# A change to a kernel

A Trainium2 kernel in raw Bass. Each change is traced through the code before it is run; then its result is given, and at the end why.

## The inputs

From the reference program:

~~~python
D_MODEL = 1024
BATCH = 1
SEQ = 256
DEPTH = 1
HEAD_DIM = 64
NSA_HEADS = 8
NSA_GROUPS = 2
NSA_REP = NSA_HEADS // NSA_GROUPS
CMP_BLOCK = 32
CMP_STRIDE = 16
CMP_HIDDEN = 256
SEL_BLOCK = 64
SEL_TOPK = 16
NSA_WINDOW = 512
NSA_QBLOCK = 128
SWA_HEADS = 8
SWA_KV_HEADS = 2
SWA_REP = SWA_HEADS // SWA_KV_HEADS
SWA_WINDOW = 128
SWA_QBLOCK = 128
D_FF = 4 * D_MODEL
NUM_BUCKETS = 32
MAX_DISTANCE = 1024
N_BIAS_HEADS = NSA_HEADS + SWA_HEADS
RMS_EPS = 1e-6
NSA_Q_DIM = NSA_HEADS * HEAD_DIM
NSA_KV_DIM = NSA_GROUPS * HEAD_DIM
SWA_Q_DIM = SWA_HEADS * HEAD_DIM
SWA_KV_DIM = SWA_KV_HEADS * HEAD_DIM
IN_SIZES = (NSA_Q_DIM,) + (NSA_KV_DIM,) * 6 + (3 * NSA_HEADS, SWA_Q_DIM, SWA_KV_DIM, SWA_KV_DIM, D_MODEL, D_MODEL)
IN_DIM = int(sum(IN_SIZES))
IN_OFFSETS = tuple(int(o) for o in np.cumsum(IN_SIZES)[:-1])
DEPTH_2 = 2
N_A_LAYERS = DEPTH_2 // 2
N_B_LAYERS = DEPTH_2 - N_A_LAYERS
POOL_WINDOWS = (2, 4, 8, 16)
N_POOL_GROUPS = len(POOL_WINDOWS)
HEAD_DIM_2 = 128
def setup_inputs(seed=0):
    out = dict(first_inputs(seed))
    for name, value in second_inputs(seed + 1).items():
        if name != "x":
            out[name + "_2"] = value
    return out
def setup_inputs(seed=0):
    import zlib
    import numpy as np
    out = dict(_drawn_inputs(seed))
    spreads = {}
    factors = {'attn_sinks': 6.858, 'kv_norm_2': 4.908, 'k_norm_2': 8.0, 'q_norm_2': 8.0}
    for name, (base, spread) in spreads.items():
        noise = np.random.default_rng([zlib.crc32(name.encode()), seed]).standard_normal(out[name].shape)
        drawn = base * np.exp(spread * noise) if base else spread * noise
        out[name] = jnp.asarray(drawn.astype(out[name].dtype))
    for name, factor in factors.items():
        out[name] = (out[name] * factor).astype(out[name].dtype)
    return out
~~~

## The kernel

This version passes the check below. Parts that the changes do not touch are left out, as marked.

~~~python
from contextlib import ExitStack
import math
import numpy as np
import concourse.bass as bass
from concourse import mybir
F32 = mybir.dt.float32
F32R = mybir.dt.float32r
ALU = mybir.AluOpType
ACT = mybir.ActivationFunctionType
AX = mybir.AxisListType
P = 128
T = 256
D = 1024
KT = D // P
HD = 64
# ... lines 16 to 19 left out
SLOT = 2048
# ... lines 21 to 23 left out
NMOD = 20
# ... lines 25 to 31 left out
for _n, _w in STAGES:
# ... lines 33 to 62 left out
for _n in ("mlp", "ffn0", "ffn1", "ffn2"):
    for _m in list(range(2, 32, 2)) + [31]:
        JOBS_AT[START[_n] + _m] = next(_jobs)
PIECES = []
WINDOW = {}
PIECES_AT = {}
PAIR_SUMMED = {}
def _piece(mod, half, b, col):
    pair = next(p for p, mods in enumerate(PAIR_MODS) if mod in mods)
# ... lines 72 to 82 stand in the diff
                        (("ffn2", 6), ((11, 1, 7, 0),)),
                        (("ffn2", 8), ((12, None, 7, 0),)),
                        ((6, 0), ((13, None, 7, 0),)),
                        ((6, 1), ((15, None, 6, 0), (14, 0, 4, 0), (14, 1, 5, 0))),
                        (("wq", 2), ((16, None, 7, 0),))):
    _r = range(len(PIECES), len(PIECES) + len(_pieces))
# ... lines 89 to 92 left out
    else:
        WINDOW[_where] = _r
BIAS_COPIES = 32
VEC = {"mix_pre": 0, "mix_post": 8, "mlp_pre": 16, "mlp_post": 24, "norm_g": 32, "pool_scale": 80,
       "kv_norm": 88, "c": 96, "k_norm": 104, "q_norm": 105}
# ... lines 98 to 104 stand in the diff
NCST = _at
def shape_constants():
    c = np.zeros((P, NCST), np.float32)
    def put(name, a):
        lo, hi = CST[name]
        c[:, lo:hi] = a.reshape(P, hi - lo)
    q = np.arange(P)[:, None]
    put("ident", np.eye(P, dtype=np.float32))
    put("ones", np.ones((P, P), np.float32))
    put("swap", np.eye(P, dtype=np.float32)[:, (np.arange(P) + 64) % P])
    second = np.where(P + q - np.arange(T)[None] >= 0, 0.0, NEG)
    put("causal", second.astype(np.float32))
    inv = (10000.0 ** (-(np.arange(0, P, 2) / float(P)))).astype(np.float32)
    ang = np.arange(T, dtype=np.float32)[:, None] * inv[None, :]
    cos, sin = np.cos(ang).T, np.sin(ang).T
    put("cos", np.concatenate([cos, cos], 0))
    put("sin", np.concatenate([-sin, sin], 0))
    end = np.arange(NCMP) * 16 + 31
    m = np.full((P, 2, 16), NEG, np.float32)
# ... lines 124 to 131 stand in the diff
    large = 16 + (np.log(df / np.float32(16)) / np.float32(math.log(64)) * np.float32(16)).astype(np.int32)
    bucket = np.where(d < 16, d, np.minimum(large, 31))
    onehot = (bucket[None] == np.arange(32)[:, None]).astype(np.float32)
# ... lines 135 to 147 stand in the diff
        def sem(name):
            return ctx.enter_context(nc.semaphore(name))
        raw = sb("raw", [P, 3, SLOT])
        whi = sb("whi", [P, 3, SLOT], F32R)
        wlo = sb("wlo", [P, 3, SLOT], F32R)
        ada = sb("ada", [P, 2, SLOT])
        acc = sb("acc", [P, 3, SLOT])
        xt = sb("xt", [P, 2, D])
        full = sb("full", [P, KT, T])
        uhi = sb("uhi", [P, KT, T], F32R)
        ulo = sb("ulo", [P, KT, T], F32R)
        cst = sb("cst", [P, NCST])
        wide = sb("wide", [P, 4096])
        arena = sb("arena", [P, 5504])
# ... lines 162 to 165 left out
        mods = sb("mods", [P, NMOD, KT])
        scal = sb("scal", [P, 8, KT])
        st = sb("st", [P, 2, 8])
# ... lines 169 to 173 left out
        wg = sb("wg", [P, KT, 24])
        posx = sb("posx", [P, 2, 16])
        h1 = sb("h1", [P, 2, 2, 32])
        kcT = sb("kcT", [P, 16])
        cmpS = sb("cmpS", [P, 3, 16])
        bank = [ctx.enter_context(nc.psum_tensor(f"bank{i}", [P, 512], F32)) for i in range(8)]
# ... lines 180 to 186 stand in the diff
            v = buf[:, a:a + n]
            if len(dims) == 2:
                return v.rearrange("p (a b) -> p a b", a=dims[0])
            if len(dims) == 3:
                return v.rearrange("p (a b c) -> p a b c", a=dims[0], b=dims[1])
            return v
# ... lines 193 to 207 left out
        onehot = mix[0:32, 512:896]
# ... lines 209 to 216 left out
        mix_t = cols(mix, 0, 2, D)
        wide_t = cols(wide, 0, 2, D)
        def xs_of(e):
            return mix_t if e else wide_t
        act_g = cols(mix, 0, 2, 256)
        hf2 = cols(mix, 512, 2, 256)
        hf5 = cols(mix, 0, 2, 512)
        full2 = cols(mix, 0, KT, T)
# ... lines 225 to 232 stand in the diff
        tmp2 = cols(arena, 2048, KT, T)
        hroot = [cols(arena, 0, KT, T), cols(mix, 0, KT, T)]
        loaded = [sem(f"loaded{i}") for i in range(3)]
# ... lines 236 to 244 left out
        f_ready = sem("f_ready")
        f_root = sem("f_root")
        hi_done = sem("hi_done")
        lo_done = sem("lo_done")
        pe_done = sem("pe_done")
# ... lines 250 to 256 stand in the diff
        vec_done = sem("vec_done")
        late_done = sem("late_done")
        c_ready = sem("c_ready")
        x_ready = sem("x_ready")
        u0_ready = sem("u0_ready")
        u_turned = sem("u_turned")
        u_full = sem("u_full")
        u_hi = sem("u_hi")
        u_lo = sem("u_lo")
# ... lines 266 to 310 left out
        y_lo = sem("y_lo")
        g_act = sem("g_act")
        h_full = sem("h_full")
# ... lines 314 to 321 stand in the diff
        r_root = sem("r_root")
        r_swap = sem("r_swap")
        r_done = sem("r_done")
# ... lines 325 to 328 left out
        def v8(buf, n):
            return buf[:, ring(n), :].rearrange("p (k c) -> p k c", k=8)
# ... lines 331 to 378 left out
        def hidden_bank(name, i, t):
            return bank[t] if i == 0 and name != "ffn2" else bank[4 + t]
        F_END = {1: START["mlp"], 2: START["ffn0"], 3: START["pool"], 4: START["ffn1"], 5: START["kv"],
                 6: START["wq"], 7: START["ffn3"], 8: N_SLOTS}
        F_ROW = {1: 1, 2: 2, 3: 0, 4: 1, 5: 2, 6: 1, 7: 2, 8: 0}
# ... lines 384 to 394 stand in the diff
        def _(sp):
            def slot(n, view, src):
                if before(n):
                    sp.wait_ge(lo_done, before(n))
                sp.dma_start(view(raw, n), src).then_inc(loaded[ring(n)], 16)
                if n in JOBS_AT:
                    job(JOBS_AT[n])
            def job(j):
                pair, k = j // KT, j % KT
                rows = slice(k * P, k * P + P)
                if pair == 5:
                    src = A["ada_w_2"][:, rows, 8 * D:9 * D].rearrange("l p c -> p l c")
                elif pair == 4:
                    src = A["kv_ada_w_2"][rows, :].rearrange("p (a c) -> p a c", a=2)
                else:
                    layer, at = (0, pair) if pair < 4 else (1, pair - 6)
                    src = A["ada_w_2"][layer, rows, 2 * at * D:2 * (at + 1) * D].rearrange("p (a c) -> p a c", a=2)
                if j >= 2:
                    sp.wait_ge(ada_used, j - 1)
                sp.dma_start(ada[:, j % 2, :].rearrange("p (a c) -> p a c", a=2), src).then_inc(ada_loaded[j % 2], 16)
# ... lines 415 to 417 left out
            sp.dma_start(ident, cst_dram[:, 0:P]).then_inc(cst_in, 16)
            for t in range(2):
                sp.dma_start(xt[:, t, :], A["x"][0, t * P:(t + 1) * P, :]).then_inc(x_in[t], 16)
            for n in range(8):
# ... lines 422 to 426 left out
                if n == 2:
                    sp.dma_start(cst[:, P:CST["cos"][0]], cst_dram[:, P:CST["cos"][0]]).then_inc(cst_rest, 16)
# ... lines 429 to 435 left out
            def up(n):
# ... lines 437 to 439 left out
                sp.wait_ge(lo_done, before(s))
# ... lines 441 to 497 left out
            for t in range(2):
                for c in range(2):
                    sp.wait_ge(x_ready, 28 + 2 * t + c + 1)
                    sp.dma_start(out[0, t * P:(t + 1) * P, 512 * c:512 * c + 512],
                                 xt[:, t, 512 * c:512 * c + 512]).then_inc(out_dma, 16)
            sp.wait_ge(out_dma, 64)
        @block.gpsimd
        def _(pool):
            for dst, src in late_loads():
                pool.dma_start(dst, src).then_inc(late_in, 16)
            nc.gpsimd.memset(hsplit[:, 960:1060].bitcast(F32), 0.0).then_inc(parts_clear, 1)
            pool.wait_ge(bvec_done, 1)
            pool.dma_start(bias_dram.rearrange("q h c -> h q c"),
                           bvec.unsqueeze(1).to_broadcast([16, BIAS_COPIES, 384])).then_inc(bvec_out, 16)
            pool.wait_ge(in_taken, 3)
            for g in range(2):
                src = kvr[g * HD:(g + 1) * HD]
                pool.dma_start(kvx[0:HD, :, g, :], src).then_inc(kvx_in, 16)
                pool.dma_start(kvx[HD:P, :, g, 0:T - 1], src[:, :, 1:T]).then_inc(kvx_in, 16)
            pool.wait_ge(bvec_out, 16)
            def toeplitz(dst, h, count):
                for q in range(0, P, BIAS_COPIES):
                    src = bass.AP(bias_dram.tensor, 127 - q + 384 * h,
                                  [[16 * 384 - 1, BIAS_COPIES], [384, count], [1, T]])
                    pool.dma_start(dst[q:q + BIAS_COPIES], src).then_inc(bias_in, 16)
# ... lines 523 to 527 left out
            def row(key, at, src):
                pool.dma_start(crow[at], src.partition_broadcast(P)).then_inc(row_in[key], 16)
            def ada_row(key, at, m):
                row(key, at, A["ada_b_2"][m // 9, (m % 9) * D:(m % 9 + 1) * D])
            pool.wait_ge(s_max, NU)
            pool.wait_ge(s_pv, NU)
            pool.wait_ge(bias_in, 48 * (P // BIAS_COPIES))
            row("mix_post", 1, A["norm_mix_post"][0])
# ... lines 536 to 543 stand in the diff
            ada_row("c8", 2, 8)
            pool.wait_ge(x_ready, 12)
            ada_row("c17", 0, 17)
            pool.wait_ge(x_ready, 16)
            ada_row("c11", 1, 11)
            pool.wait_ge(x_ready, 20)
            ada_row("c14", 2, 14)
        @block.tensor
        def _(pe):
            def mm3(o, sh, sl, mh, ml, start, stop, skip=False):
                nc.tensor.matmul(o, sh, mh, start=start, stop=False, skip_group_check=skip)
                nc.tensor.matmul(o, sh, ml, start=False, stop=False, skip_group_check=skip)
                return nc.tensor.matmul(o, sl, mh, start=False, stop=stop, skip_group_check=skip)
            def tokens(t):
                return slice(t * P, (t + 1) * P)
# ... lines 559 to 561 left out
            def partition_sum(r):
                pair, which, mod, half, at, col = PIECES[r]
                pe.wait_ge(ada_used, KT * (pair + 1))
# ... lines 565 to 571 left out
                else:
                    ins = nc.tensor.matmul(bank[at][:], ones, a[:, 512 * half:512 * half + 512], start=True, stop=True)
                ins.then_inc(ada_sum, 1)
            def piece(n):
                if n in PIECES_AT:
                    pe.wait_ge(mods_done, PIECES_AT[n])
# ... lines 578 to 591 stand in the diff
                    ins.then_inc(u_turned, 1)
            def keep_busy(count, o):
                for _ in range(count):
                    nc.tensor.transpose(o[:, 0:P], ident, ident)
            def first_chunk(n, e, o):
# ... lines 597 to 603 stand in the diff
                        pe.wait_ge(lo_done, n + q + 1)
                        pe.wait_ge(u_lo, 4 * e + 2 * t + q + 1)
                        for k in range(4):
                            ins = u_part(o[t][:], n + q, 4 * q + k, k, t, q == 0 and k == 0, q == 1 and k == 3)
                        if t == 1:
                            ins.then_inc(pe_done, 1)
# ... lines 610 to 613 left out
            def u_slot(n, q, o):
                pe.wait_ge(lo_done, n + 1)
# ... lines 616 to 618 left out
                ins.then_inc(pe_done, 1)
# ... lines 620 to 637 left out
            def down_wait(n, p):
                pe.wait_ge(lo_done, n + 1)
# ... lines 640 to 644 left out
            def down(n, p, first=False):
                down_wait(n, p)
                down_half(n, p, 0, first)
                down_half(n, p, 1, first).then_inc(pe_done, 1)
                piece(n)
            def down_last(n, p):
                down_wait(n, p)
                for t in range(2):
                    for c in range(2):
                        down_part(n, p, t, c, False, True).then_inc(pe_done if t and c else f_ready, 1)
# ... lines 655 to 659 left out
            nc.tensor.transpose(bank[7][:, 384:392], vrows[0:8, 0, :], ident[0:8, 0:8]).then_inc(mix_pre_t, 1)
# ... lines 661 to 675 left out
            def q_half(n, q, banks):
                pe.wait_ge(lo_done, n + 1)
                wh, wl = v4(whi, n), v4(wlo, n)
                for t in range(4):
                    o = banks[t // 2][:, (t % 2) * T:(t % 2 + 1) * T]
                    for k in range(4):
                        kk = 4 * q + k
# ... lines 683 to 820 left out
            def half(h):
# ... lines 822 to 866 left out
            for q in range(4):
# ... lines 868 to 870 left out
                for t in range(2):
                    if q == 0 and t == 1:
                        pe.wait_ge(y_taken, 3)
                    for c in range(2):
                        ins = out_part(n, 2 * q, t, c, bank[0:4], q == 0, q == 3)
                        if q == 3 and not (t and c):
                            ins.then_inc(f_ready, 1)
                ins.then_inc(pe_done, 1)
# ... lines 879 to 901 left out
            def ffn(name, e):
# ... lines 903 to 930 left out
                down_half(n, p0 + i - 1, 0, False)
                turn_h(p0 + i, c0 + i, hf2, 0)
                down_half(n, p0 + i - 1, 1, False).then_inc(pe_done, 1)
# ... lines 934 to 956 stand in the diff
                    pe.wait_ge(r_copy, 8 * r + 2 * b + 2)
                    nc.tensor.matmul(bank[b][:, :], ones, hroot[r][:, 2 * b:2 * b + 2, :], start=True,
                                     stop=True).then_inc(r_ss, 1)
            def swap_halves(r):
                for b in range(4):
                    pe.wait_ge(r_root, 4 * r + b + 1)
                    src = q2 if r else tmp2
                    nc.tensor.matmul(bank[b][:, :], const("swap"), src[:, 2 * b:2 * b + 2, :], start=True,
                                     stop=True).then_inc(r_swap, 1)
# ... lines 966 to 980 left out
            pe.wait_ge(x_ready, 24)
            keep_busy(8, bank[3])
            turn_u(6, 1)
            pe.wait_ge(u_lo, 26)
# ... lines 985 to 992 left out
            pe.wait_ge(mods_done, len(PIECES))
# ... lines 994 to 997 left out
            for q in range(4):
                n = START["wo"] + q
                pe.wait_ge(lo_done, n + 1)
                pe.wait_ge(o_lo, 4 + q + 1)
                for t in range(2):
                    for c in range(2):
                        ins = out_part(n, 2 * q, t, c, bank[4:8], q == 0, q == 3)
                        if q == 3 and not (t and c):
                            ins.then_inc(f_ready, 1)
                ins.then_inc(pe_done, 1)
            ffn("ffn3", 7)
        @block.scalar
        def _(act):
            own = [0]
            def link(ins):
                own[0] += 1
                ins.then_inc(act_own, 1)
                act.wait_ge(act_own, own[0])
            def conv(n):
                if n >= N_SLOTS:
                    return
                act.wait_ge(loaded[ring(n)], filled(n))
                if before(n):
                    act.wait_ge(pe_done, before(n))
                if n in QUERY_SLOTS:
                    for g in range(2):
                        ins = nc.scalar.activation(paired(whi, n, g), grouped(raw, n, g), ACT.Copy)
                else:
                    ins = nc.scalar.activation(whi[:, ring(n), :], raw[:, ring(n), :], ACT.Copy)
                ins.then_inc(hi_done, 1)
# ... lines 1028 to 1030 left out
            def square(src, junk, t, at):
                return nc.scalar.activation(junk, src, ACT.Square, accum_out=cell(t, at))
            def root(t, at):
                link(nc.scalar.activation(cell(t, at + 2), cell(t, at), ACT.Identity, bias=eps[:], scale=1.0 / D))
                link(nc.scalar.activation(cell(t, at + 3), cell(t, at + 1), ACT.Ln, bias=cell(t, at + 2), scale=1.0 / D))
                return nc.scalar.activation(cell(t, at + 3), cell(t, at + 3), ACT.Exp, scale=-0.5)
            def half_of(buf, t, c):
                return buf[:, t, 512 * c:512 * c + 512]
            def norm(v, t, parts=(0, 1)):
                for c in parts:
                    if v:
                        act.wait_ge(x_ready, 4 * (v - 1) + 2 * t + c + 1)
                    link(square(half_of(xt, t, c), half_of(xs_of(v), t, c), t, c))
                if 1 not in parts:
                    return
                link(root(t, 0))
                for c in range(2):
                    nc.scalar.activation(half_of(xs_of(v), t, c), half_of(xt, t, c), ACT.Copy,
                                         scale=cell(t, 3)).then_inc(u0_ready, 1)
            def post(v):
                for t in range(2):
                    for c in range(2):
                        wait_f(act, v, t, c)
                        link(square(f_bank(v, t, c)[:], half_of(mix_t, t, c), t, 4 + c))
# ... lines 1055 to 1061 stand in the diff
            def turn(v, n, normed=False, silu=False):
                conv(n + 1)
                if normed:
                    post(v)
                norm(v, 0)
                norm(v, 1, parts=(0,))
# ... lines 1068 to 1073 left out
            for n, (dst, src) in enumerate(const_loads()):
                act.dma_start(dst, src).then_inc(consts_in if n else mix_pre_in, 16)
# ... lines 1076 to 1081 left out
            nc.scalar.activation(st[:, :, 3], st[:, :, 3], ACT.Exp, scale=-0.5).then_inc(root0, 1)
# ... lines 1083 to 1089 left out
            def entries_hi(a):
                act.wait_ge(blk_full, a + 1)
                nc.scalar.activation(bpart_hi, blk[:, a, :], ACT.Copy).then_inc(blk_hi, 1)
            for n in range(8):
                act.wait_ge(pe_done, {0: 2, 3: 5}.get(n, n + 1))
# ... lines 1095 to 1111 left out
            def take_gates(chunk, func, b):
                act.wait_ge(pe_done, G + 2 * chunk + 2)
# ... lines 1114 to 1195 left out
            def y_high(c):
                for q in (2 * c, 2 * c + 1):
                    act.wait_ge(y_turned, q + 1)
                    nc.scalar.activation(uhi[:, 2 * q:2 * q + 2, :], bank[4 + q][:], ACT.Copy).then_inc(y_hi, 1)
            act.wait_ge(pe_done, UP + 4)
# ... lines 1201 to 1208 left out
            def h_high(p):
                act.wait_ge(h_turned, p + 1)
                if p >= 2:
                    act.wait_ge(pe_done, PIECE_SLOT[p - 2] + 1)
                nc.scalar.activation(hb(p)[0], bank[6][:], ACT.Copy).then_inc(h_hi, 1)
            def take_hidden(i):
                act.wait_ge(pe_done, START["mlp"] + MLP_AT["g", i, 1] + 1)
# ... lines 1216 to 1231 left out
            def ffn(name):
                b, p0, c0 = START[name], PIECE0[name], CHUNK0[name]
                for at, (kind, i, q) in enumerate(FFN_ORDER[:-2]):
                    if (kind, q) == ("g", 0) and i > 0:
                        h_high(p0 + i - 1)
                    if (kind, q) == ("g", 1):
                        act.wait_ge(pe_done, b + at + 1)
# ... lines 1239 to 1241 left out
                    conv(b + at + 3)
                h_high(p0 + FFN_N - 1)
                nc.scalar.preload_act_table_set(LN_EXP)
# ... lines 1245 to 1262 stand in the diff
            norm(4, 1, parts=(1,))
            nc.scalar.preload_act_table_set(SILU)
            u_high(4, 1)
            conv(n + 3)
            ffn("ffn1")
            b = START["kv"]
            turn(5, b)
            def rotary_copy(r, q, scalar, dst):
                nc.scalar.activation(dst[:, 2 * q:2 * q + 2, :], bank[q][:], ACT.Copy, scale=scalar).then_inc(r_copy, 1)
# ... lines 1272 to 1278 left out
            def take_v(c):
                for t in range(2):
                    nc.scalar.activation(v2[:, t, 512 * c:512 * c + 512], bank[4 + 2 * c + t][:], ACT.Copy).then_inc(v2_taken, 1)
            def u2_high(c):
                s = slice(4 * c, 4 * c + 4)
                nc.scalar.activation(uhi[:, s, :], full2[:, s, :], ACT.Copy).then_inc(u2_hi, 1)
            conv(b + 3)
            act.wait_ge(pe_done, b + 2)
            take_v(0)
            conv(b + 4)
            for q in range(4):
                act.wait_ge(pe_done, b + 3 + q)
                rotary_copy(0, q, vec[:, VEC["k_norm"]:VEC["k_norm"] + 1], tmp2)
                conv(b + 5 + q)
            act.wait_ge(pe_done, b + 7)
# ... lines 1294 to 1297 left out
            act.wait_ge(pe_done, b + 8)
# ... lines 1299 to 1305 left out
            for q in range(4):
                act.wait_ge(pe_done, b + q + 1)
# ... lines 1308 to 1323 left out
        def _(dve):
            own = [0]
            def link(ins):
                own[0] += 1
                ins.then_inc(dve_own, 1)
                dve.wait_ge(dve_own, own[0])
            def job(j):
# ... lines 1331 to 1333 left out
                if k == 0:
                    if pair >= 2:
                        dve.wait_ge(ada_sum, PAIR_SUMMED[pair - 2])
                    nc.vector.tensor_scalar(a, ada[:, j % 2, :], csilu[:, 0:1], None, ALU.mult).then_inc(ada_used, 1)
                    return
                dve.wait_ge(ada_used, j)
                nc.vector.scalar_tensor_tensor(out=a, in0=ada[:, j % 2, :], scalar=csilu[:, k:k + 1], in1=a,
                                               op0=ALU.mult, op1=ALU.add).then_inc(ada_used, 1)
            def conv(n):
                if n >= N_SLOTS:
                    return
                dve.wait_ge(hi_done, n + 1)
                if n in QUERY_SLOTS:
                    for g in range(2):
                        ins = nc.vector.tensor_tensor(paired(wlo, n, g), grouped(raw, n, g),
                                                      paired(whi, n, g).bitcast(F32), ALU.subtract)
                else:
                    ins = nc.vector.tensor_tensor(wlo[:, ring(n), :], raw[:, ring(n), :],
                                                  whi[:, ring(n), :].bitcast(F32), ALU.subtract)
                ins.then_inc(lo_done, 1)
                if n in JOBS_AT:
                    job(JOBS_AT[n])
# ... lines 1356 to 1365 stand in the diff
                    pair, which, m, half, at, col = PIECES[r]
                    if half is None:
                        nc.vector.tensor_tensor(mods[:, m, :], bank[at][:, col:col + KT], adab[:, KT * m:KT * m + KT],
                                                ALU.add).then_inc(mods_done, 1)
# ... lines 1370 to 1380 stand in the diff
                                                            in1=g, op0=ALU.add, op1=ALU.mult))
            def take_piece(n):
                if n in PIECES_AT:
                    take_sums([PIECES_AT[n]])
            def take_window(v, parts=(0, 1)):
                take_sums([r for part in parts for r in WINDOW.get((v, part), ())])
            def add_x(v, t, c):
                s = slice(512 * c, 512 * c + 512)
                w = F_WEIGHT[v] if v in F_WEIGHT else st[:, t, 7:8]
                wait_f(dve, v, t, c)
                link(nc.vector.scalar_tensor_tensor(out=mix_t[:, t, s], in0=f_bank(v, t, c)[:], scalar=w,
                                                    in1=crow[F_ROW[v]][:, s], op0=ALU.mult, op1=ALU.mult))
                nc.vector.tensor_tensor(xt[:, t, s], xt[:, t, s], mix_t[:, t, s], ALU.add).then_inc(x_ready, 1)
            def affine(dst, t, c, g, shift, done):
                if shift is None:
                    s = slice(4 * c, 4 * c + 4)
                    nc.vector.tensor_tensor(dst[:, s, t * P:(t + 1) * P],
                                            bank[2 * t + c][:].rearrange("p (k n) -> p k n", k=4),
                                            g[:, s].unsqueeze(2).to_broadcast([P, 4, P]), ALU.mult).then_inc(done, 1)
                    return
                for k in range(4):
                    kk = 4 * c + k
# ... lines 1403 to 1405 left out
            def make_full(e, t, g, shift):
                for c in range(2):
                    dve.wait_ge(u_turned, 4 * e + 2 * t + c + 1)
                    affine(full, t, c, g, shift, u_full)
            def u_low(e, t):
                for c in range(2):
                    dve.wait_ge(u_hi, 4 * e + 2 * t + c + 1)
                    s = slice(4 * c, 4 * c + 4)
                    nc.vector.tensor_tensor(ulo[:, s, t * P:(t + 1) * P], full[:, s, t * P:(t + 1) * P],
                                            uhi[:, s, t * P:(t + 1) * P].bitcast(F32), ALU.subtract).then_inc(u_lo, 1)
            def add_all(v):
                for t in range(2):
                    if v not in F_WEIGHT:
                        dve.wait_ge(f_root, 2 * (v - 1) + t + 1)
                    for c in range(2):
                        add_x(v, t, c)
# ... lines 1422 to 1460 left out
            for a in range(2):
                entries = blk[:, a, :].rearrange("p (i g j) -> p i g j", i=16, g=2)
                for g in range(2):
                    tok = kvx[:, a, g, :].rearrange("p (j i r) -> p i j r", i=8, r=2)
# ... lines 1465 to 1484 left out
            mask = const("cmpmask").rearrange("p (t n) -> p t n", t=2)
# ... lines 1486 to 1573 left out
            def y_low(c):
                for q in (2 * c, 2 * c + 1):
                    dve.wait_ge(y_hi, q + 1)
                    s = slice(2 * q, 2 * q + 2)
                    nc.vector.tensor_tensor(ulo[:, s, :], bank[4 + q][:].rearrange("p (a b) -> p a b", a=2),
                                            uhi[:, s, :].bitcast(F32), ALU.subtract).then_inc(y_lo, 1)
# ... lines 1580 to 1597 left out
            dve.wait_ge(row_in["mix_post"], 16)
# ... lines 1599 to 1601 left out
            def h_low(p):
                dve.wait_ge(h_hi, p + 1)
                nc.vector.tensor_tensor(hb(p)[1], bank[6][:], hb(p)[0].bitcast(F32), ALU.subtract).then_inc(h_lo, 1)
# ... lines 1605 to 1612 left out
            dve.wait_ge(row_in["mlp_post"], 16)
# ... lines 1614 to 1616 left out
            def ffn(name):
                b, p0, c0 = START[name], PIECE0[name], CHUNK0[name]
                g0 = 2 * (c0 - MLP_N)
                for at, (kind, i, q) in enumerate(FFN_ORDER[:-2]):
                    if (kind, q) == ("g", 0) and i > 0:
                        h_low(p0 + i - 1)
                    if (kind, q) == ("g", 1):
                        for t in range(2):
                            dve.wait_ge(g_act, g0 + 2 * i + t + 1)
                            nc.vector.tensor_tensor(hf2[:, t, :], act_g[:, t, :], hidden_bank(name, i, t)[:, 256:512],
                                                    ALU.mult).then_inc(h_full, 1)
# ... lines 1628 to 1631 left out
                    if name == "ffn0" and at == 6:
                        dve.wait_ge(row_in["pool_scale"], 16)
                        nc.vector.tensor_tensor(crow[1], crow[1], crow[2], ALU.mult).then_inc(c5_scaled, 1)
# ... lines 1635 to 1671 stand in the diff
            b = START["kv"]
            turn(5, b, scal[:, SA["kv"], :], mods[:, 18, :])
            take_window(5)
            for t in range(2):
                for c in range(2):
                    affine(full2, t, c, scal[:, SA["ffn2"], :], mods[:, 9, :], u2_full)
# ... lines 1678 to 1681 left out
            def rotary(r, src, turned, dst):
                for q in range(4):
# ... lines 1684 to 1689 left out
                    nc.vector.tensor_tensor(dst[:, s, :], dst[:, s, :], hroot[r][:, s, :], ALU.mult).then_inc(r_done, 1)
                dve.wait_ge(r_done, 4 * r + 4)
            def u2_low(c):
                dve.wait_ge(u2_hi, c + 1)
                s = slice(4 * c, 4 * c + 4)
                nc.vector.tensor_tensor(ulo[:, s, :], full2[:, s, :], uhi[:, s, :].bitcast(F32),
                                        ALU.subtract).then_inc(u2_lo, 1)
# ... lines 1697 to 1724 left out
            turn(7, b, scal[:, SA["ffn3"], :], mods[:, 15, :])
            conv(b + 2)
            ffn("ffn3")
            add_all(8)
def kernel(**inputs):
# ... lines 1730 to 1736 stand in the diff
        arrays["in_" + name] = a
        aps[name] = nc.dram_tensor("in_" + name, a.shape, mybir.dt.from_np(a.dtype), kind="ExternalInput").ap()
    tabs = []
    for name, a in tables.items():
        arrays[name] = a
        tabs.append(nc.dram_tensor(name, a.shape, F32, kind="ExternalInput").ap())
# ... lines 1743 to 1747 left out
~~~

## The check

Each version is built for the chip and then run in the instruction-level simulator with its race detector on. The run must end, and the outputs must be finite and agree with the reference within bounds. A version can fail by a data race, a semaphore race, a deadlock, NaN or inf, wrong values, a read of memory that it has not written, or a refusal by the build. The simulator fills memory that was never written with NaN and refuses most reads of bytes that still belong to an earlier tile.

## Change 1, to the kernel above

~~~diff
--- before.py
+++ after.py
@@ -72,11 +72,17 @@
     PIECES.append((pair, PAIR_MODS[pair].index(mod), mod, half, b, col))
     PAIR_SUMMED[pair] = len(PIECES)
 for _where, _pieces in (((1, 0), ((0, None, 7, 0), (1, None, 7, 8))),
-                        ((1, 1), ((3, None, 7, 16), (2, 0, 4, 0), (2, 1, 5, 0))),
-                        ((2, 0), ((4, None, 7, 0), (6, None, 7, 8), (7, None, 7, 16))),
+                        ((1, 1), ((2, 0, 4, 0), (2, 1, 5, 0), (3, 0, 6, 0))),
+                        (("mlp", 3), ((3, 1, 7, 0),)),
+                        ((2, 0), ((4, 0, 6, 0), (4, 1, 7, 0))),
                         ((2, 1), ((5, 0, 4, 0), (5, 1, 5, 0))),
-                        ((3, 1), ((18, None, 7, 0), (19, None, 7, 8), (8, 0, 4, 0), (8, 1, 5, 0))),
-                        ((4, 0), ((17, 0, 4, 0), (17, 1, 5, 0))),
+                        (("ffn0", 3), ((6, None, 7, 0),)),
+                        (("ffn0", 5), ((7, None, 7, 0),)),
+                        ((3, 0), ((18, None, 7, 0),)),
+                        ((3, 1), ((19, None, 7, 8), (8, 0, 4, 0))),
+                        ((4, 0), ((8, 1, 5, 0),)),
+                        ((4, 1), ((17, 0, 6, 0),)),
+                        (("ffn1", 3), ((17, 1, 7, 0),)),
                         ((5, 0), ((9, None, 7, 0),)),
                         ((5, 1), ((10, None, 7, 8),)),
                         (("ffn2", 4), ((11, 0, 7, 0),)),
@@ -98,7 +104,7 @@
 NVEC = 106
 CST = {}
 _at = 0
-for _n, _w in (("ident", 128), ("ones", 128), ("swap", 128), ("causal", 256), ("cmpmask", 32), ("poolrc", 64),
+for _n, _w in (("ident", 128), ("ones", 128), ("swap", 128), ("causal", 256), ("cmpmask", 32),
                ("cos", 256), ("sin", 256)):
     CST[_n] = (_at, _at + _w)
     _at += _w
@@ -124,8 +130,13 @@
     for t in range(2):
         m[:, t, :NCMP] = np.where(end[None] <= t * P + q, 0.0, NEG)
     put("cmpmask", m)
-    rc = np.stack([1.0 / np.minimum(np.arange(16) + 1, w) for w in (2, 4, 8, 16)]).astype(np.float32)
-    put("poolrc", np.broadcast_to(rc[None], (P, 4, 16)))
+    band = []
+    tok = np.arange(T)
+    for w in (2, 4, 8, 16):
+        ago = tok[None] - tok[:, None]
+        m = np.where((ago >= 0) & (ago < w), 1.0 / np.minimum(tok[None] + 1, w), 0.0) - np.eye(T)
+        band.append(np.concatenate([m[:P, :P], m[:P, P:P + 16], m[P:, P:]], 1))
+    band = np.concatenate(band, 1).astype(np.float32)
     dist = 255 - np.arange(384)
     d = np.maximum(dist, 0)
     df = np.maximum(d, 1).astype(np.float32)
@@ -135,13 +146,13 @@
     mask = np.zeros((16, 384), np.float32)
     mask[:8] = np.where(dist < 0, NEG, 0.0)
     mask[8:] = np.where((dist < 0) | (dist >= 128), NEG, 0.0)
-    return c, onehot, mask
+    return c, onehot, mask, band
 NAMES = ["x", "norm_mix_pre", "norm_mix_post", "norm_mlp_pre", "norm_mlp_post", "w_in", "cmp_pos_k", "cmp_w1_k",
          "cmp_w2_k", "cmp_pos_v", "cmp_w1_v", "cmp_w2_v", "attn_sinks", "rel_bias", "w_up_nsa", "w_up_swa",
          "w_out", "w_mlp_in", "w_mlp_out", "c_2", "ada_w_2", "ada_b_2", "norm_g_2", "ffn_w_in_2", "ffn_w_out_2",
          "pool_w_2", "pool_scale_2", "kv_norm_2", "kv_ada_w_2", "kv_ada_b_2", "w_kv_2", "k_norm_2", "w_q_2",
          "q_norm_2", "w_o_2"]
-def build(nc, A, cst_dram, onehot_dram, dmask_dram, bias_dram, out):
+def build(nc, A, cst_dram, onehot_dram, dmask_dram, band_dram, bias_dram, out):
     with ExitStack() as ctx:
         def sb(name, shape, dt=F32):
             return ctx.enter_context(nc.sbuf_tensor(name, shape, dt))
@@ -180,7 +191,7 @@
         def const(name):
             return cst[:, CST[name][0]:CST[name][1]]
         ident, ones = const("ident"), const("ones")
-        SA = {"ffn0": 0, "pool": 1, "ffn1": 2, "kv": 3, "ffn2": 4, "moba": 5, "ffn3": 6}
+        SA = {"ffn0": 0, "ffn1": 2, "kv": 3, "ffn2": 4, "moba": 5, "ffn3": 6}
         QSC = 7
         def cols(buf, a, *dims):
             n = int(np.prod(dims))
@@ -225,8 +236,9 @@
         crow = [acc[:, 2, 0:D], acc[:, 2, D:2 * D], arena[:, 4480:5504]]
         def hb(p):
             return hsplit[:, (p % 2) * 1024:(p % 2) * 1024 + 512], hsplit[:, (p % 2) * 1024 + 512:(p % 2) * 1024 + 1024]
-        pool_a = cols(wide, 0, KT, 272)
-        pool_b = cols(arena, 0, KT, 272)
+        crow += [arena[:, 0:D], arena[:, D:2 * D]]
+        band = cols(arena, 2048, 4, 272)
+        pool_g = arena[:, 3136:3136 + D]
         k2 = cols(wide, 0, KT, T)
         v2 = cols(wide, 2048, 2, D)
         q2 = cols(arena, 0, KT, T)
@@ -250,7 +262,7 @@
         ada_used = sem("ada_used")
         ada_sum = sem("ada_sum")
         mods_done = sem("mods_done")
-        row_in = {key: sem("row_" + key) for key in ("mix_post", "mlp_post", "pool_scale", "c2", "c5", "c8", "c11",
+        row_in = {key: sem("row_" + key) for key in ("mix_post", "mlp_post", "pool_scale", "c2", "c3", "c4", "c5", "c8", "c11",
                                                     "c14", "c17")}
         c5_scaled = sem("c5_scaled")
         vec_t = sem("vec_t")
@@ -314,8 +326,9 @@
         h_turned = sem("h_turned")
         h_hi = sem("h_hi")
         h_lo = sem("h_lo")
-        pool_copied = sem("pool_copied")
-        pool_full = sem("pool_full")
+        pool_in = sem("pool_in")
+        pool_root = sem("pool_root")
+        pool_h = sem("pool_h")
         v2_taken = sem("v2_taken")
         r_copy = sem("r_copy")
         r_ss = sem("r_ss")
@@ -384,11 +397,11 @@
         F_WEIGHT = {3: 0.5, 4: 1.0, 5: 0.5, 6: 0.5, 7: 1.0, 8: 0.5}
         def f_bank(v, t, c):
             return bank[(4 if v == 7 else 0) + 2 * t + c]
+        def turned(e):
+            return e - (e > 3)
         def wait_f(eng, v, t, c):
             if t == 1 and c == 1:
                 eng.wait_ge(pe_done, F_END[v])
-            elif v == 4:
-                eng.wait_ge(f_ready, 3 * (v - 1) + {(0, 0): 1, (1, 0): 2, (0, 1): 3}[t, c])
             else:
                 eng.wait_ge(f_ready, 3 * (v - 1) + 2 * t + c + 1)
         @block.sync
@@ -536,8 +549,12 @@
             row("mlp_post", 2, A["norm_mlp_post"][0])
             ada_row("c2", 0, 2)
             pool.dma_start(cst[:, CST["cos"][0]:], cst_dram[:, CST["cos"][0]:]).then_inc(rotary_in, 16)
+            ada_row("c3", 3, 3)
             pool.wait_ge(x_ready, 4)
             ada_row("c5", 1, 5)
+            ada_row("c4", 4, 4)
+            pool.dma_start(pool_g, A["norm_g_2"][0, 1].partition_broadcast(P)).then_inc(pool_in, 16)
+            pool.dma_start(band, band_dram).then_inc(pool_in, 16)
             pool.wait_ge(x_ready, 8)
             row("pool_scale", 2, A["pool_scale_2"][0])
             pool.wait_ge(c5_scaled, 1)
@@ -578,14 +595,14 @@
                     partition_sum(PIECES_AT[n])
             def window(v, part):
                 for r in WINDOW.get((v, part), ()):
-                    if r and r == WINDOW.get((v, 0), WINDOW[v, part])[0]:
+                    if v != 4 and r and r == WINDOW.get((v, 0), WINDOW[v, part])[0]:
                         pe.wait_ge(mods_done, r)
                     partition_sum(r)
             def window_taken(v):
                 pe.wait_ge(mods_done, max(WINDOW[w][-1] for w in WINDOW if w[0] == v) + 1)
             def turn_u(e, t):
                 for c in range(2):
-                    pe.wait_ge(u0_ready, 4 * e + 2 * t + c + 1)
+                    pe.wait_ge(u0_ready, 4 * turned(e) + 2 * t + c + 1)
                     for k in range(4):
                         ins = nc.tensor.transpose(bank[2 * t + c][:, k * P:(k + 1) * P],
                                                   xs_of(e)[:, t, 512 * c + k * P:512 * c + (k + 1) * P], ident)
@@ -597,7 +614,10 @@
                 window(e, 0)
                 turn_u(e, 0)
                 window(e, 1)
-                if e in (4, 5, 7):
+                if e == 4:
+                    pe.wait_ge(x_ready, 16)
+                    keep_busy(8, bank[3])
+                if e in (5, 7):
                     keep_busy(10 if e == 5 else 14, bank[3 if e == 7 else 6])
                 for t in range(2):
                     for q in range(2):
@@ -934,23 +954,41 @@
                 piece(n)
                 down_last(b + FFN_AT["d", i, 0], p0 + i)
             ffn("ffn0", 2)
+            def windows(t, c):
+                pe.wait_ge(pool_h, 2 * t + c + 1)
+                for k in range(4):
+                    kk = 4 * c + k
+                    h = wide_t[:, t, kk * P:(kk + 1) * P]
+                    ins = nc.tensor.matmul(bank[2 * t + c][:, k * P:(k + 1) * P], h,
+                                           band[:, kk // 2, 144:272] if t else band[:, kk // 2, 0:P],
+                                           start=t == 0, stop=True, skip_group_check=True)
+                ins.then_inc(u_turned, 1)
+            def windows_across():
+                pe.wait_ge(x_ready, 12)
+                for kk in range(KT):
+                    nc.tensor.matmul(bank[2 + kk // 4][:, kk % 4 * P:kk % 4 * P + 16], wide_t[:, 0, kk * P:(kk + 1) * P],
+                                     band[:, kk // 2, P:144], start=kk % 4 == 0, stop=False, skip_group_check=True)
+            def pooled(t):
+                for c in range(2):
+                    pe.wait_ge(u_lo, 12 + 2 * t + c + 1)
+                    for g in (2 * c, 2 * c + 1):
+                        for k in range(2):
+                            ins = mm3(bank[2 * t + c][:, (g % 2) * T:(g % 2 + 1) * T], uhi[:, 2 * g + k, tokens(t)],
+                                      ulo[:, 2 * g + k, tokens(t)], v8(whi, n)[:, 2 * g + k, :],
+                                      v8(wlo, n)[:, 2 * g + k, :], k == 0, k == 1)
+                    ins.then_inc(pe_done if t and c else f_ready, 1)
             n = START["pool"]
-            turn_u(3, 0)
-            keep_busy(14, bank[6])
-            turn_u(3, 1)
+            pe.wait_ge(pool_in, 32)
+            windows(0, 0)
+            windows(0, 1)
+            window(3, 0)
+            windows_across()
+            pe.wait_ge(lo_done, n + 1)
+            pooled(0)
+            windows(1, 0)
+            windows(1, 1)
             window(3, 1)
-            pe.wait_ge(pool_full, 3)
-            keep_busy(24, bank[6])
-            pe.wait_ge(lo_done, n + 1)
-            for g, t in ((0, 0), (1, 0), (0, 1), (1, 1), (2, 0), (3, 0), (2, 1), (3, 1)):
-                if t == 0:
-                    pe.wait_ge(u_lo, 12 + g + 1)
-                for k in range(2):
-                    ins = mm3(bank[2 * t + g // 2][:, (g % 2) * T:(g % 2 + 1) * T], uhi[:, 2 * g + k, tokens(t)],
-                              ulo[:, 2 * g + k, tokens(t)], v8(whi, n)[:, 2 * g + k, :], v8(wlo, n)[:, 2 * g + k, :],
-                              k == 0, k == 1)
-                if g % 2:
-                    ins.then_inc(pe_done if (g, t) == (3, 1) else f_ready, 1)
+            pooled(1)
             ffn("ffn1", 4)
             def head_sums(r):
                 for b in range(4):
@@ -1055,7 +1093,7 @@
                     root(t, 4).then_inc(f_root, 1)
             def u_high(e, t):
                 for c in range(2):
-                    act.wait_ge(u_full, 4 * e + 2 * t + c + 1)
+                    act.wait_ge(u_full, 4 * turned(e) + 2 * t + c + 1)
                     s = slice(4 * c, 4 * c + 4)
                     nc.scalar.activation(uhi[:, s, t * P:(t + 1) * P], full[:, s, t * P:(t + 1) * P],
                                          ACT.Copy).then_inc(u_hi, 1)
@@ -1245,18 +1283,18 @@
             ffn("ffn0")
             n = START["pool"]
             conv(n + 1)
-            norm(3, 0)
-            norm(3, 1)
             for t in range(2):
                 for c in range(2):
-                    act.wait_ge(u_full, 4 * 3 + 2 * t + c + 1)
-                    s = slice(4 * c, 4 * c + 4)
-                    nc.scalar.activation(pool_a[:, s, 16 + t * P:16 + (t + 1) * P], full[:, s, t * P:(t + 1) * P],
-                                         ACT.Copy).then_inc(pool_copied, 1)
-            conv(n + 2)
-            for g in range(4):
-                act.wait_ge(pool_full, g + 1)
-                nc.scalar.activation(uhi[:, 2 * g:2 * g + 2, :], full[:, 2 * g:2 * g + 2, :], ACT.Copy).then_inc(u_hi, 1)
+                    act.wait_ge(x_ready, 8 + 2 * t + c + 1)
+                    link(square(half_of(xt, t, c), half_of(mix_t, t, c), t, c))
+                root(t, 0).then_inc(pool_root, 1)
+            for t in range(2):
+                for c in range(2):
+                    act.wait_ge(u_turned, 12 + 2 * t + c + 1)
+                    nc.scalar.activation(uhi[:, 4 * c:4 * c + 4, t * P:(t + 1) * P],
+                                         bank[2 * t + c][:].rearrange("p (k n) -> p k n", k=4), ACT.Copy).then_inc(u_hi, 1)
+                if t == 0:
+                    conv(n + 2)
             norm(4, 0)
             norm(4, 1, parts=(0,))
             u_high(4, 0)
@@ -1356,10 +1394,10 @@
             def norm_g(layer, sub):
                 a = VEC["norm_g"] + 8 * (3 * layer + sub)
                 return vec[:, a:a + 8]
-            GAIN_OF = {1: ("ffn0", norm_g(0, 0)), 4: ("pool", norm_g(0, 1)), 7: ("ffn1", norm_g(0, 2)),
+            GAIN_OF = {1: ("ffn0", norm_g(0, 0)), 7: ("ffn1", norm_g(0, 2)),
                        19: ("kv", vec[:, vrow("kv_norm")]), 10: ("ffn2", norm_g(1, 0)), 13: ("moba", norm_g(1, 1)),
                        16: ("ffn3", norm_g(1, 2))}
-            ROW_OF = {2: 0, 5: 1, 8: 2, 17: 0, 11: 1, 14: 2}
+            ROW_OF = {2: 0, 5: 1, 8: 2, 17: 0, 11: 1, 14: 2, 3: 3, 4: 4}
             def take_sums(pieces):
                 dve.wait_ge(ada_sum, pieces[-1] + 1)
                 for r in pieces:
@@ -1370,11 +1408,15 @@
                     else:
                         dve.wait_ge(row_in[f"c{m}"], 16)
                         c = crow[ROW_OF[m]][:, 512 * half:512 * half + 512]
-                        nc.vector.scalar_tensor_tensor(out=c, in0=bank[at][:], scalar=1.0, in1=c, op0=ALU.add,
-                                                       op1=ALU.add).then_inc(mods_done, 1)
+                        nc.vector.scalar_tensor_tensor(out=c, in0=bank[at][:], scalar=0.0 if m == 3 else 1.0, in1=c,
+                                                       op0=ALU.add, op1=ALU.add).then_inc(mods_done, 1)
                 dve.wait_ge(mods_done, pieces[-1] + 1)
                 for r in pieces:
-                    m = PIECES[r][2]
+                    m, half = PIECES[r][2:4]
+                    if m == 4:
+                        dve.wait_ge(pool_in, 32)
+                        c = slice(512 * half, 512 * half + 512)
+                        link(nc.vector.tensor_tensor(crow[4][:, c], crow[4][:, c], pool_g[:, c], ALU.mult))
                     if m in GAIN_OF:
                         name, g = GAIN_OF[m]
                         link(nc.vector.scalar_tensor_tensor(out=scal[:, SA[name], :], in0=mods[:, m, :], scalar=1.0,
@@ -1635,37 +1677,37 @@
                         dve.wait_ge(c5_scaled, 1)
             ffn("ffn0")
             n = START["pool"]
-            nc.vector.memset(pool_a[:, :, 0:16], 0.0)
-            nc.vector.memset(pool_b[:, :, 0:16], 0.0)
-            add_all(3)
-            for t in range(2):
-                make_full(3, t, scal[:, SA["pool"], :], mods[:, 3, :])
+            def pool_input(t):
+                dve.wait_ge(pool_root, t + 1)
+                for c in range(2):
+                    s = slice(512 * c, 512 * c + 512)
+                    link(nc.vector.scalar_tensor_tensor(out=wide_t[:, t, s], in0=xt[:, t, s], scalar=st[:, t, 3:4],
+                                                        in1=crow[4][:, s], op0=ALU.mult, op1=ALU.mult))
+                    nc.vector.tensor_tensor(wide_t[:, t, s], wide_t[:, t, s], crow[3][:, s], ALU.add).then_inc(pool_h, 1)
+            def pool_low(t):
+                for c in range(2):
+                    dve.wait_ge(u_hi, 12 + 2 * t + c + 1)
+                    s = slice(4 * c, 4 * c + 4)
+                    nc.vector.tensor_tensor(ulo[:, s, t * P:(t + 1) * P], bank[2 * t + c][:].rearrange("p (k n) -> p k n", k=4),
+                                            uhi[:, s, t * P:(t + 1) * P].bitcast(F32), ALU.subtract).then_inc(u_lo, 1)
+            def add_half(v, t):
+                for c in range(2):
+                    add_x(v, t, c)
+            add_half(3, 0)
             conv(n + 1)
+            add_half(3, 1)
+            pool_input(0)
+            pool_low(0)
+            pool_input(1)
+            add_half(4, 0)
+            pool_low(1)
+            add_half(4, 1)
+            make_full(4, 0, scal[:, SA["ffn1"], :], mods[:, 6, :])
+            u_low(4, 0)
+            conv(n + 2)
+            make_full(4, 1, scal[:, SA["ffn1"], :], mods[:, 6, :])
+            u_low(4, 1)
             take_window(3)
-            dve.wait_ge(pool_copied, 4)
-            src, dst = pool_a, pool_b
-            for g in range(4):
-                s = 1 << g
-                link(nc.vector.tensor_tensor(dst[:, 2 * g:, 16:], src[:, 2 * g:, 16:], src[:, 2 * g:, 16 - s:272 - s], ALU.add))
-                own_tiles = dst[:, 2 * g:2 * g + 2, 16:]
-                rc = const("poolrc")[:, g * 16:(g + 1) * 16].unsqueeze(1).to_broadcast([P, 2, 16])
-                h = full[:, 2 * g:2 * g + 2, :]
-                spare = src[:, 2 * g:2 * g + 2, 16:32]
-                link(nc.vector.tensor_tensor(spare, own_tiles[:, :, 0:16], rc, ALU.mult))
-                nc.vector.tensor_tensor(h[:, :, 0:16], spare, h[:, :, 0:16], ALU.subtract)
-                nc.vector.scalar_tensor_tensor(out=h[:, :, 16:], in0=own_tiles[:, :, 16:], scalar=0.5 / s, in1=h[:, :, 16:],
-                                               op0=ALU.mult, op1=ALU.subtract).then_inc(pool_full, 1)
-                src, dst = dst, src
-            for g in range(4):
-                dve.wait_ge(u_hi, 12 + g + 1)
-                s = slice(2 * g, 2 * g + 2)
-                nc.vector.tensor_tensor(ulo[:, s, :], full[:, s, :], uhi[:, s, :].bitcast(F32),
-                                        ALU.subtract).then_inc(u_lo, 1)
-            conv(n + 2)
-            add_all(4)
-            for t in range(2):
-                make_full(4, t, scal[:, SA["ffn1"], :], mods[:, 6, :])
-                u_low(4, t)
             take_window(4)
             conv(n + 3)
             ffn("ffn1")
@@ -1730,7 +1772,7 @@
     import concourse.bacc as bacc
     from concourse.bass_utils import run_bass_kernel_spmd
     nc = bacc.Bacc("TRN2", target_bir_lowering=False, num_devices=1)
-    tables = dict(zip(("table_cst", "table_onehot", "table_mask"), shape_constants()))
+    tables = dict(zip(("table_cst", "table_onehot", "table_mask", "table_band"), shape_constants()))
     arrays, aps = {}, {}
     for name in NAMES:
         a = np.ascontiguousarray(inputs[name])
~~~

### Trace

1. The hunks, in order.
   - PIECES: mods 3, 4, 6, 7, 8, 17, 18 get new windows, slots or banks (4, 5, 6, 7).
   - CST drops `poolrc`; `shape_constants` builds `band`, [128, 1088].
   - `build` gains `band_dram`; `SA` loses "pool".
   - `crow` gains arena 0:1024 and 1024:2048; `band` is arena 2048:3136, `pool_g` 3136:4160.
   - Semaphores: `c3`, `c4`, `pool_in`, `pool_root`, `pool_h` added; `pool_copied`, `pool_full` removed.
   - `turned(e)` added; `wait_f` loses its v == 4 case.
   - The Pool queue gains four loads. PE `window`, `turn_u`, `first_chunk` change, and the pool stage becomes band matmuls.
   - ACT and DVE pool stages are rewritten; `take_sums` handles mods 3 and 4; `kernel` names a fourth table.

2. Does the piece order match `ada_sum`? Lists run (1,0), (1,1), mlp 3, (2,0), (2,1), ffn0 3, ffn0 5, (3,0), (3,1), (4,0), (4,1), ffn1 3, which is stage order. The job source gives pair 2 mods 4, 5; pair 3 mods 6, 7; pair 4 mods 18, 19; pair 5 mods 8, 17. Sixteen jobs per stage would put pair 3 from mlp+18, pair 4 from ffn0+2, pair 5 from ffn0+18, pair 6 from ffn1+2, pair 7 from ffn1+18. Their `PAIR_SUMMED[pair - 2]` waits need sums at mlp 3, (2,1), ffn0 5, (3,1), ffn1 3, each earlier. Conv of ffn1+2 is `conv(n + 3)`, after `take_window(4)`. No cycle there. The mlp calls of `piece` and `take_piece` are among left-out lines, so slot 3 of mlp cannot be confirmed.

3. Is removing the `mods_done` wait for v == 4 dangerous? Window 3 uses bank 7 (columns 0 and 8) and bank 4; window 4 uses bank 5 and bank 6. PE writes 5 and 6 before `take_window(3)` reads 7 and 4, which are different banks. The next piece on bank 7, ffn1 3, starts with `pe.wait_ge(mods_done, PIECES_AT[n])`. Within window 3, DVE waits `ada_sum` for the last piece, so bank 7 column 0 is not read while column 8 is written.

4. Rows. `ada_row("c3", 3, 3)` signals `row_c3`; `take_sums` waits `row_in[f"c{m}"]` and `ROW_OF` maps 3 to 3, 4 to 4. Mod 3 adds 0.0 (shift), mod 4 adds 1.0, then `crow[4]` is multiplied by `pool_g` after `pool_in` reaches 32, both DMAs complete. That is g·(1+scale). Spaces: 2048 + 4·272 = 3136, plus 1024 = 4160, below crow[2] at 4480. `c4`, band and pool_g load after x_ready 4. `c3` loads after s_max, s_pv and bias_in only; the arena's attention views are left out, so arena 0:1024 being free then is undecided here.

5. Band load: `pool.dma_start(band, band_dram)` has dst [128, 4, 272] and src [128, 1088]. Element order is the same, 1088 contiguous per partition. Whether the builder insists on equal ranks is not stated; no refusal can be derived.

6. Band mathematics. `ago` is destination minus source; the matrix is 1/min(t+1, w) inside the window, less identity, as the old subtract gave. Columns 0:128 are first-to-first, 128:144 first-to-second, 144:272 second-to-second. Window 16 reaches 15 back, so destinations 128..142 suffice in 16 columns. The matmul with h as stationary gives [feature, token]; `kk // 2` selects the 256-wide group.

7. Do the flags of banks 2 and 3 accumulate properly? `windows_across` starts only at kk % 4 == 0, clearing the bank's bits; the three others find clear bits and overwrite. `windows(1, c)` has start False: columns 0:16 of each block add, 16:128 overwrite. The Trainium skill's PSUM page gives exactly this add-or-overwrite rule by bit. Between them, `pooled(0)` starts groups in banks 0 and 1 only, and window(3,0) and (3,1) use banks 7 and 4, so bits in 2 and 3 survive. Quadrants are full.

8. Bank hand-over. `windows(0, 0)` waits pool_h 1, issued on DVE after `add_half(3, 1)`, whose PSUM reads are linked; banks 0..3 are drained. ACT reads bank 0 at u_turned 13, DVE at u_hi 13, then PE overwrites it in `pooled(0)` at u_lo 13. For t=1 the values are 15, 15, 15. First trip to last, 13..16, the counters advance by four, so e=4 begins at 17 for u_turned, u_hi and u_lo.

9. Counters that no longer advance at e=3: `u0_ready` and `u_full`. `turned(4)` is 3, so both waits start at 13; `turned(7)` is 6. `make_full` still waits u_turned 4e, right since windows increments it.

10. Does f order still match? `pooled` signals (0,0), (0,1), (1,0) on f_ready 10, 11, 12, then pe_done n+1 = F_END[4]. The generic `wait_f` gives 9+1, 9+2, 9+3.

11. SBUF reuse. DVE writes wide_t; norm(4,0) rewrites it at x_ready 13, which follows f_ready 10, after every matmul of windows(0) and windows_across; the tensor-engine page says matmuls complete in program order. norm(4,1) follows pooled(1) likewise. ACT squares put junk in mix_t after x_ready 9..12; add_x(4) rewrites mix_t after pool_root. The st cell t,3 is rewritten only after x_ready 13 or 15, behind pool_input.

12. Engine cycle? DVE: add 3, pool_input(0), pool_low(0), pool_input(1), add 4 half 0, pool_low(1), add 4 half 1, make_full(4,0). ACT finishes both squares before its u_turned waits, and x_ready 12 precedes pool_input(0). PE reaches pooled(0) on u_lo 13, then windows(1) on pool_h 3, already available. First_chunk waits x_ready 16 after turn_u(4,0), while add_half(4,1) precedes make_full. `conv(n + 2)` precedes make_full(4,1), so lo_done for slot ffn1+1 is met before the second half is needed. `keep_busy(8, bank[3])` follows x_ready 16, so bank 3 is read by then.

13. Operands: one PSUM input in `pool_low`, fp32 pairs in band matmuls, Copy from PSUM on ACT; all legal. The removed poolrc has no printed reader left.

14. Forecast: no fault is established. The riskiest access is the split accumulation in banks 2 and 3, closed by `start=t == 0` with the clear in `start=kk % 4 == 0`. Remaining doubt sits with the early c3 load, the mlp slot-3 piece and the rank of the band load. A pass is expected.

Verdict before the run: it passes the check (chance of passing: 71 in 100).

### Result

The version passed the check. It also gave the right result on a Trainium2 chip.

## Why change 1 passed

A near version deadlocked:

~~~text
DeadlockException: Deadlock detected!
simulate(): machine quiescent with 64 timeline(s) still parked — deadlock:
  core 0 I-10781: parked on SemWait { wait: SyncWait { sync_type: semaphore, id: 140, ant_name: Some("u_turned"), wait_mode: sem_ge_imm, wait_value: Some(17), wait_reg: None }, receive_overhead_ns: 7 }
  core 0 I-376: parked on SemWait { wait: SyncWait { sync_type: semaphore, id: 117, ant_name: Some("lo_done"), wait_mode: sem_ge_imm, wait_value: Some(96), wait_reg: None }, receive_overhead_ns: 0 }
[cut]
~~~

From that version to this one:

~~~diff
--- before.py
+++ after.py
@@ -398,4 +398,6 @@
         def f_bank(v, t, c):
             return bank[(4 if v == 7 else 0) + 2 * t + c]
+        def turned(e):
+            return e - (e > 3)
         def wait_f(eng, v, t, c):
             if t == 1 and c == 1:
@@ -601,5 +603,5 @@
             def turn_u(e, t):
                 for c in range(2):
-                    pe.wait_ge(u0_ready, 4 * e + 2 * t + c + 1)
+                    pe.wait_ge(u0_ready, 4 * turned(e) + 2 * t + c + 1)
                     for k in range(4):
                         ins = nc.tensor.transpose(bank[2 * t + c][:, k * P:(k + 1) * P],
@@ -1092,5 +1094,5 @@
             def u_high(e, t):
                 for c in range(2):
-                    act.wait_ge(u_full, 4 * e + 2 * t + c + 1)
+                    act.wait_ge(u_full, 4 * turned(e) + 2 * t + c + 1)
                     s = slice(4 * c, 4 * c + 4)
                     nc.scalar.activation(uhi[:, s, t * P:(t + 1) * P], full[:, s, t * P:(t + 1) * P],
~~~

The easiest break was a wait whose count assumes four increments per turn. The rewritten pool stage transposes nothing: `norm(3, 0)`, `norm(3, 1)` and the `make_full(3, ...)` loop are gone, so `u0_ready` and `u_full` skip turn 3. `u_turned`, `u_hi` and `u_lo` still advance by four there, from `windows`, the ACT copies and `pool_low`. After turns 0, 1 and 2 `u0_ready` stands at 12 by the printed numbering, and `norm(4, 0)` brings 13 and 14. `return e - (e > 3)` makes `turned(4)` 3, so `turn_u(4, 0)` waits for 13 and 14.

The near version had `4 * e`. For e = 4 its first wait was 17, while turn 4 can bring only 16 in all, so PE stopped before the transposes. `u_turned` was then left at 16, and `make_full(4, 0)` parks on `u_turned` 17, exactly the value in I-10781. Which stream I-376 (`lo_done` 96) belongs to is not named; likely a queue stalled behind these. `u_high` would have waited for `u_full` 17 as well, so both replaced lines are needed. The deciding rule comes from the code: a wait count must be one that the increments really issued can reach. The message shows the effect one step on, at `u_turned`; the `u0_ready` wait itself is not among its printed lines.

The trace in hindsight. The forecast was right. Step 9 decided it: it names the two counters that stop at turn 3 and checks `turned(4)`.

Step 11 is false in "norm(4,0) rewrites it", said of wide_t: `return mix_t if e else wide_t` sends turn 4 to mix_t, so that reuse does not exist. Step 12's "already available" is false: `pool_input(1)` is issued after `pool_low(0)`, so nothing puts pool_h 3 before PE's wait; no cycle follows. Step 7's "Between them" holds for `pooled(0)` alone: `window(3, 0)` stands before `windows_across()` and `window(3, 1)` after `windows(1, 1)`; its conclusion about banks 2 and 3 stands.

Step 3 weighed bank reuse only. Without `v != 4`, PE would wait for mods that `take_window(3)` takes after `u_low(4, 1)`, which needs that PE (not run).

Steps 2 and 4 rested on left-out lines. The pass settles the band load's shape, the early c3 load and mlp slot 3 for this build.

To carry over. When a stage stops using a shared step, list every semaphore that step raised and recount each later wait by stage number; some counters may go on advancing through the replacement code while others skip.
